# A change to a kernel

A Trainium2 kernel in raw Bass. Each change is traced through the code before it is run; then its result is given, and at the end why.

## The inputs

From the reference program:

~~~python
D_MODEL = 1024
BATCH = 1
SEQ = 256
DEPTH = 2
N_MIXERS = 2
HEAD_DIM = 64
MEM_LEN = 256
MEM_HEADS = 4
MIX_HEADS = D_MODEL // HEAD_DIM - MEM_HEADS
SWA_Q_HEADS = MIX_HEADS
SWA_KV_HEADS = MIX_HEADS // 4
WINDOW = 128
BLOCK = 128
DIFF_HEADS = MIX_HEADS // 2
DIFF_V_DIM = 2 * HEAD_DIM
N_EXPERTS = 64
TOP_K = 8
N_GROUPS = 8
TOPK_GROUPS = 4
EXPERT_HIDDEN = D_MODEL // 4
SHARED_HIDDEN = D_MODEL // 4
ROUTED_SCALE = 2.5
MOE_BLOCK = 256
DN_ALPHA = (2.0 * DEPTH) ** 0.25
DN_BETA = (8.0 * DEPTH) ** -0.25
LN_EPS = 1e-5
NEG = -1e30
kernel_name = 'hybrid_swa_sink_diffattn_memxattn_moe_deepnorm'
_drawn_inputs = setup_inputs
def setup_inputs(seed: int = 0) -> dict:
    key = jax.random.key(seed)
    ks = jax.random.split(key, 24)
    D = D_MODEL
    n_a = (DEPTH + 1) // 2
    n_b = DEPTH // 2
    sd = D ** -0.5
    nrm = lambda k, shape, scale: jax.random.normal(k, shape, jnp.float32) * scale
    qa, kva = SWA_Q_HEADS * HEAD_DIM, SWA_KV_HEADS * HEAD_DIM
    qb, vb = DIFF_HEADS * 2 * HEAD_DIM, DIFF_HEADS * DIFF_V_DIM
    mq = MEM_HEADS * HEAD_DIM
    w_in_a = jnp.concatenate([nrm(ks[0], (n_a, D, qa + kva), sd),
                              nrm(ks[1], (n_a, D, kva), sd * DN_BETA),
                              nrm(ks[2], (n_a, D, mq), sd)], axis=-1)
    w_in_b = jnp.concatenate([nrm(ks[3], (n_b, D, 2 * qb), sd),
                              nrm(ks[4], (n_b, D, vb), sd * DN_BETA),
                              nrm(ks[5], (n_b, D, mq), sd)], axis=-1)
    w_mem_kv = jnp.concatenate([nrm(ks[6], (DEPTH, D, mq), sd),
                                nrm(ks[7], (DEPTH, D, mq), sd * DN_BETA)], axis=-1)
    return {
        'x': nrm(ks[8], (BATCH, SEQ, D), 1.0),
        'mem': nrm(ks[9], (BATCH, MEM_LEN, D), 1.0),
        'w_in_a': w_in_a,
        'sinks': nrm(ks[10], (n_a, SWA_Q_HEADS), 0.5),
        'w_in_b': w_in_b,
        'lambda_qk': nrm(ks[11], (n_b, 4, HEAD_DIM), 0.1),
        'subln_g': 1.0 + nrm(ks[12], (n_b, DIFF_V_DIM), 0.02),
        'w_mem_kv': w_mem_kv,
        'w_out': nrm(ks[13], (DEPTH, D, D), sd * DN_BETA),
        'ln_g': 1.0 + nrm(ks[14], (DEPTH, 2, D), 0.02),
        'ln_b': nrm(ks[15], (DEPTH, 2, D), 0.02),
        'w_router': nrm(ks[16], (DEPTH, D, N_EXPERTS), sd),
        'router_bias': nrm(ks[17], (DEPTH, N_EXPERTS), 0.01),
        'w_gate': nrm(ks[18], (DEPTH, N_EXPERTS, D, EXPERT_HIDDEN), sd),
        'w_up': nrm(ks[19], (DEPTH, N_EXPERTS, D, EXPERT_HIDDEN), sd),
        'w_down': nrm(ks[20], (DEPTH, N_EXPERTS, EXPERT_HIDDEN, D), EXPERT_HIDDEN ** -0.5 * DN_BETA),
        'w_shared_gate': nrm(ks[21], (DEPTH, D, SHARED_HIDDEN), sd),
        'w_shared_up': nrm(ks[22], (DEPTH, D, SHARED_HIDDEN), sd),
        'w_shared_down': nrm(ks[23], (DEPTH, SHARED_HIDDEN, D), SHARED_HIDDEN ** -0.5 * DN_BETA),
    }
def setup_inputs(seed=0):
    import zlib
    import numpy as np
    out = dict(_drawn_inputs(seed))
    spreads = {}
    factors = {'sinks': 2.99, 'subln_g': 3.894}
    for name, (base, spread) in spreads.items():
        noise = np.random.default_rng([zlib.crc32(name.encode()), seed]).standard_normal(out[name].shape)
        drawn = base * np.exp(spread * noise) if base else spread * noise
        out[name] = __import__('jax').numpy.asarray(drawn.astype(out[name].dtype))
    for name, factor in factors.items():
        out[name] = (out[name] * factor).astype(out[name].dtype)
    return out
~~~

## The kernel

This version passes the check below. Parts that the changes do not touch are left out, as marked.

~~~python
import math
from contextlib import ExitStack
import numpy as np
import concourse.bass as bass
from concourse import mybir
F32 = mybir.dt.float32
BF16 = mybir.dt.bfloat16
F32R = mybir.dt.float32r
I32 = mybir.dt.int32
ALU = mybir.AluOpType
ACT = mybir.ActivationFunctionType
AX_X = mybir.AxisListType.X
P = 128
D = 1024
# ... lines 15 to 17 left out
DEPTH = 2
# ... lines 19 to 22 left out
NE = 64
NGROUP = 8
PER_GROUP = NE // NGROUP
TOPK_GROUPS = 4
HID = D // 4
# ... lines 28 to 31 left out
WINDOW = 128
KV_COLS = 2 * KV_HEADS * HD
KT = D // P
TT = SEQ // P
FT = HID // P
SLOTS = 64
TILE_SLOTS = SLOTS // TT
NO_SLOT = 1.0e6
RING = 4
PAIRS = NE // 2
UNROLL = RING // 2
MATRIX = KT * HID
REGION = 6
# ... lines 45 to 50 stand in the diff
RES_OCTET = RES_PAIR // OCT_PAIRS
HEADS_EARLY, HEADS_LATE = slice(0, 10), slice(10, 12)
MASKED = -1.0e32
BIG = 1.0e30
NBUF = 4
BATCH = 4
# ... lines 57 to 66 left out
def build_trunk(nc, x_in, xT_in, memT_in, w_in_a, sinks, w_in_b, lambda_qk, subln_g, w_mem_kv, w_out, ln_g, ln_b,
# ... lines 68 to 111 left out
    with ExitStack() as ctx:
        def sb(name, shape, dt=F32):
            return ctx.enter_context(nc.sbuf_tensor(name, shape, dt))
        named = {}
        def sem(name):
            if name not in named:
                named[name] = ctx.enter_context(nc.semaphore(name))
            return named[name]
# ... lines 120 to 129 left out
        work_at = nc.sbuf_base
# ... lines 131 to 133 left out
        def over(name, shape, at, dt=F32):
            return nc.alloc_sbuf_tensor_at(name, shape, dt, offset=at)
# ... lines 136 to 142 left out
        heads = over("heads", [P, TT, 768], xhalf_at + 8192)
        xg = work[:, 0:4096].rearrange("p (k s) -> p k s", k=KT)
# ... lines 145 to 155 stand in the diff
        scratch = acc[:].rearrange("p t n -> p (t n)")
# ... lines 157 to 164 left out
        ident_bf = sb("ident_bf", [P, P], BF16)
        ones = sb("ones", [P, P], BF16)
# ... lines 167 to 173 stand in the diff
        slots_in_tile = slot_no[:].rearrange("p (t s) -> p t s", s=TILE_SLOTS)
        lower = sb("lower", [P, NGROUP, NGROUP])
# ... lines 176 to 179 left out
        lamv = sb("lamv", [P, 8])
# ... lines 181 to 191 left out
        hsT = route[:].rearrange("p (f i) t e -> p f (i t e)", f=FT)
        top2 = sb("top2", [P, TT, NGROUP, 8])
        gsc = sb("gsc", [P, TT, NGROUP])
# ... lines 195 to 208 stand in the diff
        cmax = sb("cmax", [P, 1])
# ... lines 210 to 212 left out
        banks = [ctx.enter_context(nc.psum_tensor(f"bank{i}", [P, 512], F32)) for i in range(8)]
        yb = banks[0:2]
        sums = banks[4:8]
        up_bank, gate_bank = banks[2], banks[3]
        gather_bank = (0, 1, 2, 0, 1, 2, 0, 2)
        first_gather_bank = (0, 2, 1, 3, 0, 1, 2, 0)
        yend_bank = (yb[1][:, 0:256], gate_bank[:, 0:256])
# ... lines 220 to 228 left out
        def item_loads(it):
            l, name = it
            at = place_of[it]
# ... lines 232 to 252 left out
        def matrices(first, n=1):
# ... lines 254 to 322 left out
        def by_column(row):
            return row.rearrange("p (m k) -> p k m", k=KT)
        def by_chunk(row):
# ... lines 326 to 332 stand in the diff
        WARM = 17
        @block.sync
        def _(sp):
# ... lines 336 to 339 left out
            def load_part(it, part):
                dst, src = item_loads(it)[part]
                sp.dma_start(dst, src).then_inc(sem(f"landed_{it[1]}_{part}"), 16)
# ... lines 343 to 397 left out
            def last_up(l, units):
                sp.wait_ge(sem(f"hidden_{l}"), units)
                dst = matrices(matrix_at(1, 0, 1), 2).rearrange("p (e k n) -> p e k n", e=2, k=KT)
                src = w_up[l, PAIRS - 1].rearrange("p e (k n) -> p e k n", k=KT)
                for half in range(2):
                    ks = slice(half * KT // 2, (half + 1) * KT // 2)
                    sp.dma_start(dst[:, :, ks, :], src[:, :, ks, :]).then_inc(sem(f"up_landed{UNROLL + half}_{l}"), 16)
# ... lines 405 to 412 stand in the diff
                sp.sem_inc(sem(f"up_landed0_{l}"), 16)
                expert(l, 1, 0, 1)
            def load_up_apart(l):
                sp.dma_start(up_apart, by_k(w_up[l, 0, :, 0, :])).then_inc(sem(f"up_apart_{l}"), 16)
# ... lines 417 to 419 left out
            rows = [[(biasrow[:], router_bias.rearrange("(o a) b -> o a b", o=1).broadcast_to([P, DEPTH, NE])),
# ... lines 421 to 425 left out
            def load_rows(l):
                for dst, src in rows[l]:
                    sp.dma_start(dst, src).then_inc(sem("rows"), 16)
            def load_norm(n, extra):
                sp.wait_ge(sem(f"hidden_{n // 2}"), extra * PAIRS + (RES_PAIR + 1))
                row_pair(n)
            def row_pair(n):
                for i, w in enumerate((ln_g, ln_b)):
                    sp.dma_start(lnrow[:, i, :], w[n // 2, n % 2:n % 2 + 1, :].broadcast_to([P, D])).then_inc(sem(f"lnrow{n}"), 16)
            extra = None
            for l in range(DEPTH):
                for it in pre[l]:
                    if it[1] in before_it[l]:
                        used(sp, (l, before_it[l][it[1]]))
                    elif l > 0:
                        of_pair = 0 if place_of[it] >= REGION else 1
                        sp.wait_ge(sem(f"down_done_{l - 1}"), extra * NE + (NE - RING + 2 * of_pair + 2))
# ... lines 443 to 452 left out
                    if it == (0, "out0"):
                        load_rows(0)
                        for i, w in enumerate((ln_g, ln_b)):
                            sp.dma_start(lnrow[:, i, :], w[0, 0:1, :].broadcast_to([P, D])).then_inc(sem("lnrow0"), 16)
                        load_x()
                        pair(0, 0, 0, 2)
                    if it == (1, "in2"):
# ... lines 460 to 466 stand in the diff
                        for e in range(2):
# ... lines 468 to 538 left out
                with sp.If(extra > 0):
                    with sp.Fori(0, extra) as r:
# ... lines 541 to 544 left out
                            sp.sem_inc(sem(f"down_rest{e}_{l}"), 16)
# ... lines 546 to 551 stand in the diff
                            reload_down(l, before + UNROLL * i, i - 1, 1)
# ... lines 553 to 566 left out
            def store(t, cols):
                sp.dma_start(out[0, t * P:(t + 1) * P, cols], x[:, t, cols]).then_inc(sem("out"), 16)
# ... lines 569 to 577 left out
        def _(pool):
            made = sem("const")
            steps = 0
            def step(ins):
                nonlocal steps
                steps += 1
                ins.then_inc(made, 1)
                pool.wait_ge(made, steps)
            step(pool.memset(ident[:], 0.0))
            step(pool.affine_select(out=ident[:], in_=ident[:], compare_op=ALU.not_equal, fill=1.0, base=0,
                                    pattern=[[-1, P]], channel_multiplier=1))
            step(pool.tensor_copy(ident_bf[:], ident[:]))
            step(pool.memset(ones[:], 1.0))
            step(pool.affine_select(out=before[:], in_=ones[:], compare_op=ALU.is_gt, fill=0.0, base=0,
                                    pattern=[[1, P]], channel_multiplier=-1))
# ... lines 593 to 596 left out
            step(pool.affine_select(out=negdist[:], in_=negdist[:], compare_op=ALU.is_ge, fill=MASKED, base=P,
                                    pattern=[[-1, 2 * P]], channel_multiplier=1))
            step(pool.affine_select(out=negdist[:], in_=negdist[:], compare_op=ALU.is_ge, fill=MASKED,
                                    base=WINDOW - 1 - P, pattern=[[1, 2 * P]], channel_multiplier=-1))
# ... lines 601 to 610 stand in the diff
            step(pool.memset(eps[:], LN_EPS))
            assert steps == CONSTS
            for l in range(DEPTH):
                base = 0 if l == 0 else len(jobs[0])
# ... lines 615 to 661 left out
        def _(pe):
# ... lines 663 to 667 left out
            pe.wait_ge(sem("const"), IDENT)
# ... lines 669 to 677 left out
            def product(dst, pairs):
                for n, (a, b) in enumerate(pairs):
                    last = pe.matmul(dst, a, b, start=(n == 0), stop=(n == len(pairs) - 1))
                return last
# ... lines 682 to 685 left out
            for l in range(DEPTH):
# ... lines 687 to 874 left out
                        pe.wait_ge(sem("turned"), pbase + first_product(l, j))
# ... lines 876 to 885 left out
                    pe.wait_ge(sem("turned"), m0 + len(pair))
# ... lines 887 to 985 left out
                pe.wait_ge(sem("rows"), ROWS[l] * 16)
# ... lines 987 to 998 left out
                pe.wait_ge(sem("const"), CONSTS)
# ... lines 1000 to 1005 left out
                product(bank_at(g)[:, rank_columns[1]], [(ones[:], both)]).then_inc(sem("group"), 1)
# ... lines 1007 to 1009 left out
                def s_(name):
# ... lines 1011 to 1017 stand in the diff
                        if earlier:
                            chunk_out(O, earlier[-1])
                        if backs is None and k == 0:
                            pe.wait_ge(sem(f"shared_silu_{l}"), TT)
                        if backs is None and k in (1, 2):
                            pe.wait_ge(sem(f"shared_h_{l}"), k)
# ... lines 1024 to 1030 stand in the diff
                        for t in range(TT):
                            if backs is None and k == 0 and t == 1:
                                pe.wait_ge(sem("xhi"), TT * (l + 1))
                                pe.wait_ge(sem("xlo"), XLO * l + 2)
# ... lines 1035 to 1051 stand in the diff
                    b, first = j % 2, place == 0
                    pe.wait_ge(s_(f"gate_landed{2 * b}"), rs * 16 + 16)
                    if place == 1:
# ... lines 1055 to 1070 left out
                def up(U, j, rs, kept, r, place, by_halves=False):
                    b = j % 2
                    pe.wait_ge(s_("hT_ready"), U + 1)
                    pe.wait_ge(s_(f"up_landed{2 * b}"), rs * 16 + 16)
                    if not by_halves:
                        pe.wait_ge(s_(f"up_landed{2 * b + 1}"), rs * 16 + 16)
                    for e in range(2):
                        if kept:
                            pe.wait_ge(s_(f"kept_1{e}"), 16)
                    w = [up_view(b, e) for e in range(2)]
# ... lines 1081 to 1087 stand in the diff
                            pe.wait_ge(s_(f"up_landed{2 * b + 1}"), rs * 16 + 16)
                        for e in range(2):
                            last = pe.matmul(up_bank[slots_of(e), 0:HID], xg[:, k, slots_of(2 * j + e)], w[e][:, k, :],
                                             start=(k == 0), stop=(k == KT - 1))
                    last.then_inc(s_("hidden"), 1)
                def turn_h(U):
                    pe.wait_ge(s_("h_ready"), U + 1)
# ... lines 1095 to 1106 stand in the diff
                            w.append(resident_view(2, e))
                        else:
                            w.append(down_view(b, e))
                    pe.wait_ge(s_("hT_ready"), U + 2)
                    for half in range(2):
                        if half == 0:
                            pe.wait_ge(s_("xg_act"), 4 * gathers + 1)
                        else:
                            pe.wait_ge(s_("xg_dve"), 4 * gathers + 1)
                            pe.wait_ge(s_("back_ready"), turned + 1)
                            pe.wait_ge(s_("gcol_ready"), turned + 1)
# ... lines 1118 to 1135 stand in the diff
                    for e in range(2):
                        pe.wait_ge(s_(f"down_landed{2 * b + e}"), r * (STEPS * 16) + STEPS * 16)
                        w.append(down_view(b, e))
                    pe.wait_ge(s_("hT_ready"), U + 2)
                    for part, (dst, cols) in enumerate([(yb[0][:], slice(0, 512)), (yend_bank[0], slice(512, 768)),
# ... lines 1141 to 1143 left out
                                pe.wait_ge(s_(f"down_rest{e}"), r * 16 + 16)
# ... lines 1145 to 1183 stand in the diff
                    for q in ((), (0,), (1, 2, 3))[shared or 0]:
# ... lines 1185 to 1198 stand in the diff
                    for j in range(OCT_PAIRS):
                        unit(r, RES_OCTET, j, kept=(j == 0), kept_before=(j == 1))
                    with pe.Fori(RES_OCTET + 1, OCTETS - 1) as o:
                        for j in range(OCT_PAIRS):
                            unit(r, o, j)
# ... lines 1204 to 1210 stand in the diff
                    scatter_end(1).then_inc(s_("rounded"), 1)
                for n in (2, 0, 3, 1):
# ... lines 1213 to 1218 stand in the diff
            src = bank_at(G[0, f"k{n}"])
# ... lines 1220 to 1227 left out
        def _(act):
# ... lines 1229 to 1232 left out
            def copy(dst, src):
                return act.activation(dst, src, ACT.Copy)
            def scaled(dst, src):
                return act.activation(dst, src, ACT.Copy, scale=SCALE)
            for it, part in (((0, "in1"), 0), ((0, "in1"), 1), ((0, "in0"), 0), ((0, "in0"), 1)):
                dst, src = item_loads(it)[part]
                act.dma_start(dst, src).then_inc(sem(f"landed_{it[1]}_{part}"), 16)
# ... lines 1240 to 1242 left out
            for l in range(DEPTH):
# ... lines 1244 to 1299 left out
                        .then_inc(sem("turned"), 1)
# ... lines 1301 to 1347 left out
                def logit_exp(t):
                    g = G[l, f"logit{t}"]
                    filled(act, g)
                    act.activation(rsc[:, t, :], bank_at(g)[:, 0:NE], ACT.Exp, scale=-1.0).then_inc(read, 1)
# ... lines 1352 to 1358 left out
                def shared_out(t, r):
                    act.wait_ge(sem(f"shared_turned_{l}"), r * TT + (t + 1))
                    copy(hsT[:, :, t * P:(t + 1) * P], shared_hT.rearrange("p (f s) -> p f s", f=FT)).then_inc(sem(f"shared_hT_{l}"), 1)
                def s_(name):
                    return sem(f"{name}_{l}")
                def silu(U):
                    act.wait_ge(s_("gated"), U + 1)
                    act.activation(sg, gate_bank[:, 0:HID], ACT.Silu).then_inc(s_("silu"), 1)
# ... lines 1367 to 1408 stand in the diff
                act.sem_inc(s_("shared_hT"), 1)
                act.wait_ge(s_("routed"), 1)
# ... lines 1411 to 1419 stand in the diff
                    for j in range(OCT_PAIRS):
                        unit(r, OCTETS - 1, j, last=(j == OCT_PAIRS - 1), shared=j)
                act.activation(lamv[:, 7:8], eps[:], ACT.Sqrt)
                act.wait_ge(sem("x_summed"), l + 1)
                act.activation(passed, x[:, 1, :], ACT.Copy, scale=-1.0 / D, accum_out=mv[:, 1, 0:1]).then_inc(sem("mean_less"), 1)
                norm_std(2 * l + 1, 0)
                act.wait_ge(sem("mean_less"), l + 1)
                act.activation(passed, x[:, 1, :], ACT.Square, bias=mv[:, 1, 0:1], accum_out=mv[:, 1, 1:2]).then_inc(sem("stats"), 1)
                act.wait_ge(sem("stats"), TT * (2 * l + 1) + 2)
                act.activation(std[:, 1, :], mv[:, 1, 1:2], ACT.Sqrt, scale=1.0 / D, bias=eps[:]).then_inc(sem("std"), 1)
        @block.vector
        def _(dve):
# ... lines 1432 to 1438 left out
            def copy(dst, src):
                return dve.tensor_copy(dst, src)
# ... lines 1441 to 1462 left out
            for l in range(DEPTH):
# ... lines 1464 to 1493 left out
                    dve.wait_ge(sem("const"), CONSTS)
                else:
                    dve.wait_ge(sem("const"), CONSTS + GATE_STEPS + 1)
# ... lines 1497 to 1499 left out
                    dve.wait_ge(sem("rows"), ROWS[1] * 16)
# ... lines 1501 to 1599 left out
                dve.wait_ge(sem("rows"), ROWS[l] * 16)
# ... lines 1601 to 1631 left out
                def s_(name):
                    return sem(f"{name}_{l}")
                def equal(dst, slots, e, n, r):
                    dve.wait_ge(s_("slots_set"), r + 1)
                    shape = [P, TT, n, slots.shape[-1]]
# ... lines 1637 to 1645 stand in the diff
# ... lines 1646 to 1670 left out
                def gathered(O, bank_of_chunk=gather_bank):
# ... lines 1672 to 1730 stand in the diff
                    last_octet = True
                    for j in range(OCT_PAIRS):
# ... lines 1733 to 1778 left out
~~~

## The check

Each version is built for the chip and then run in the instruction-level simulator with its race detector on. The run must end, and the outputs must be finite and agree with the reference within bounds. A version can fail by a data race, a semaphore race, a deadlock, NaN or inf, wrong values, a read of memory that it has not written, or a refusal by the build. The simulator fills memory that was never written with NaN and refuses most reads of bytes that still belong to an earlier tile.

## Change 1, to the kernel above

~~~diff
--- before.py
+++ after.py
@@ -45,6 +45,8 @@
 STEPS = PAIRS // UNROLL
 OCTET = 8
 OCT_PAIRS = OCTET // 2
+QUAD = 4
+QUADS = NE // QUAD
 OCTETS = NE // OCTET
 RES_PAIR = 16
 RES_STEP = RES_PAIR // UNROLL
@@ -145,11 +147,10 @@
         hidrow = work[:, 4096:4352]
         hT = [work[:, c:c + 256].rearrange("p (f s) -> p f s", f=FT) for c in (4352, 4864)]
         sg = work[:, 4608:4864]
-        yhalf = over("yhalf", [P, 2, D], work_at + 4 * 5120, F32R)
         yend = [work[:, 5120 + c:5120 + c + 256] for c in (512, 768)]
         hot8 = over("hot8", [P, TT, OCTET * TILE_SLOTS], work_at + 4 * 7168, F32R)
-        back = [over(f"back{i}", [P, P], work_at + 4 * (8192 + P * i), F32R) for i in range(OCT_PAIRS)]
-        hot_tile = [over(f"hot_tile{i}", [P, TT, 2 * TILE_SLOTS], work_at + 4 * (8704 + 64 * i), BF16) for i in range(2)]
+        back = [over(f"back{i}", [P, TT, P], work_at + 4 * (8192 + TT * P * i), F32R) for i in range(OCT_PAIRS // 2)]
+        hot_tile = [over(f"hot_tile{i}", [P, TT, QUAD * TILE_SLOTS], work_at + 4 * (8704 + P * i), BF16) for i in range(2)]
         sgs = work[:, 3584:4096].rearrange("p (t n) -> p t n", t=TT)
         hsrow = work[:, 7680:8192].rearrange("p (t n) -> p t n", t=TT)
         shared_wd = acc[:]
@@ -167,7 +168,9 @@
         zeros = sb("zeros", [P, 512], BF16)
         before = sb("before", [P, P], BF16)
         negdist = over("negdist", [P, 2 * P], xhalf_at + 3072)
+        apart_at = nc.sbuf_base
         apart = sb("apart", [P, FT, D])
+        yhalf = [over(f"yhalf{t}", [P, 2, D], at, F32R) for t, at in enumerate((work_at + 4 * 5120, apart_at))]
         up_apart = work[:, 5120:7168].rearrange("p (k n) -> p k n", k=KT)
         iota0 = sb("iota0", [P, TT * TILE_SLOTS])
         slot_no = sb("slot_no", [P, TT * TILE_SLOTS])
@@ -195,14 +198,15 @@
         cmp1 = sb("cmp1", [P, TT, NGROUP, NGROUP])
         cmp2 = sb("cmp2", [P, TT, NGROUP, NGROUP])
         grank = sb("grank", [P, TT, NGROUP])
-        gmask = sb("gmask", [P, TT, NGROUP])
+        gmask = gsc
         goff = sb("goff", [P, TT, NGROUP])
         top8 = sb("top8", [P, TT, 8])
         chosen = sb("chosen", [P, TT, NE], BF16)
         gparts = sb("gparts", [P, TT, NE, 3], BF16)
         gcol = sb("gcol", [P, OCT_PAIRS])
-        own_block = sb("own_block", [P, 2 * TT, 3])
-        slot_parts = sb("slot_parts", [P, 2 * TT, 3])
+        own_block = sb("own_block", [P, TT, QUAD, 3])
+        slot_parts = cmp1[:].rearrange("p t g h -> p t (g h)")[:, :, 0:QUAD * 3]
+        gend = lamv[:, 5:6]
         gsum = sb("gsum", [P, TT])
         grec = sb("grec", [P, TT])
         rank = sb("rank", [P, TT, NE])
@@ -326,7 +330,7 @@
             return row.rearrange("p (k m) -> p k m", k=KT)
         block = ctx.enter_context(nc.Block())
         IDENT = 2
-        CONSTS = 15
+        CONSTS = 19
         GATE_STEPS = 6
         XLO = 3
         ROWS = (2, 5)
@@ -405,8 +409,9 @@
             def reload(l, units, i, b, kept=False):
                 reload_gate(l, units, i, b, kept)
                 reload_up(l, units, i, b, kept)
-            def next_down(l):
-                sp.dma_start(apart[:], w_down[l, 1, :, 1, :].rearrange("p (f n) -> p f n", f=FT)).then_inc(sem("down_apart"), 16)
+            def load_down_apart(l):
+                sp.dma_start(apart[:], w_down[l, 1, :, 1, :].rearrange("p (f n) -> p f n", f=FT)).then_inc(sem(f"up_apart_{l}"), 16)
+            def next_down_rest(l):
                 sp.sem_inc(sem(f"down_landed{RING - 1}_{l}"), 16)
                 expert(l, 1, RING - 1, 2)
             def next_up(l):
@@ -460,7 +465,8 @@
                         used(sp, (1, "in3"))
                         next_up(1)
                     if it == (l, "out1"):
-                        next_down(l)
+                        load_down_apart(l)
+                        next_down_rest(l)
                     if it == (l, "shared"):
                         expert(l, 0, 2, 1)
                     if it[1] == ("out0", "in2")[l]:
@@ -546,6 +552,7 @@
                         reload(l, before + 2, 0, 1)
                         reload_down(l, before + 1, 0, 0)
                         sp.wait_ge(sem(f"rounded_{l}"), r + 1)
+                        load_down_apart(l)
                         load_up_apart(l)
                         with sp.Fori(1, RES_STEP) as i:
                             reload(l, before + UNROLL * i + 1, i, 0)
@@ -601,10 +608,13 @@
             step(pool.iota(iota0[:], pattern=[[0, TT], [1, TILE_SLOTS]], base=1,
                            channel_multiplier=0, allow_small_or_imprecise_dtypes=True))
             step(pool.memset(own_block[:], 1.0))
-            step(pool.affine_select(out=own_block[:], in_=own_block[:], compare_op=ALU.is_ge, fill=0.0, base=0,
-                                    pattern=[[-TILE_SLOTS, 2 * TT], [0, 3]], channel_multiplier=1))
-            step(pool.affine_select(out=own_block[:], in_=own_block[:], compare_op=ALU.is_ge, fill=0.0, base=TILE_SLOTS - 1,
-                                    pattern=[[TILE_SLOTS, 2 * TT], [0, 3]], channel_multiplier=-1))
+            for first, block in ((0, own_block[:, 0]), (QUAD // 2, own_block[:, 1, 0:2]), (0, own_block[:, 1, 2:4])):
+                wide = block.shape[1]
+                row = first * TILE_SLOTS
+                step(pool.affine_select(out=block, in_=block, compare_op=ALU.is_ge, fill=0.0, base=-row,
+                                        pattern=[[-TILE_SLOTS, wide], [0, 3]], channel_multiplier=1))
+                step(pool.affine_select(out=block, in_=block, compare_op=ALU.is_ge, fill=0.0, base=row + TILE_SLOTS - 1,
+                                        pattern=[[TILE_SLOTS, wide], [0, 3]], channel_multiplier=-1))
             step(pool.memset(lower[:], 1.0))
             step(pool.affine_select(out=lower[:], in_=lower[:], compare_op=ALU.is_gt, fill=0.0, base=0,
                                     pattern=[[1, NGROUP], [-1, NGROUP]], channel_multiplier=0))
@@ -1011,7 +1021,7 @@
                     return sem(f"{name}_{l}")
                 def chunk_out(O, c):
                     pe.wait_ge(s_(("xg_act", "xg_dve")[c % 2]), 4 * O + c // 2 + 2)
-                def gather(O, backs, bank_of_chunk=gather_bank):
+                def gather(O, backs, bank_of_chunk=gather_bank, hTs=None):
                     pe.wait_ge(s_("hot8_ready"), O + 1)
                     for k in range(KT):
                         earlier = [c for c in range(k) if bank_of_chunk[c] == bank_of_chunk[k]]
@@ -1024,7 +1034,7 @@
                         if backs is None and k == KT // 2:
                             pe.wait_ge(sem("xlo"), XLO * (l + 1))
                         if k == 2 and backs is not None:
-                            pe.wait_ge(s_("hT_ready"), backs)
+                            pe.wait_ge(s_("hT_ready"), hTs)
                         if k == 1 and backs is not None:
                             pe.wait_ge(s_("back_ready"), backs + 1)
                             pe.wait_ge(s_("gcol_ready"), backs + 1)
@@ -1035,17 +1045,21 @@
                             last = product(banks[bank_of_chunk[k]][:, t * 256:(t + 1) * 256],
                                            [(xhalf[:, part, t, k * P:(k + 1) * P], hot8[:, t, :]) for part in range(2)])
                         last.then_inc(s_("gathered"), 1)
-                def turn_back(U, e, b):
-                    pe.wait_ge(s_("hot_ready"), U + 1)
-                    pe.wait_ge(s_("back_ready"), U + 1)
-                    pe.wait_ge(s_("gcol_ready"), U + 1)
-                    hots = hot_tile[b][:].rearrange("p t s -> p (t s)")
-                    product(banks[1][:, 128:140], [(hots, gparts[:, :, bass.ds(e, 2), :].rearrange("p t e i -> p t (e i)"))])
-                    pe.transpose(banks[1][:, 0:64].bitcast(BF16), hots, ident_bf[:]).then_inc(s_("hot_used"), 1)
+                def turn_back(Q, e, q):
+                    pe.wait_ge(s_("hot_ready"), Q + 1)
+                    pe.wait_ge(s_("back_ready"), Q + 1)
+                    pe.wait_ge(s_("gcol_ready"), Q + 1)
+                    for t in range(TT):
+                        hots = hot_tile[q][:, t, :]
+                        product(banks[1][:, P + 12 * t:P + 12 * t + 12],
+                                [(hots, gparts[:, t, bass.ds(e, QUAD), :].rearrange("p e i -> p (e i)"))])
+                        last = pe.transpose(banks[1][:, 64 * t:64 * t + 64].bitcast(BF16), hots, ident_bf[:])
+                    last.then_inc(s_("hot_used"), 1)
                 def slots_of(e, t=None):
                     first, n = (e * SLOTS, SLOTS) if t is None else (e * SLOTS + t * TILE_SLOTS, TILE_SLOTS)
                     return slice(first, first + n)
-                def rows_of(t, e=None):
+                def rows_of(odd, t, e=None):
+                    t = t ^ odd
                     first, n = (t * 2 * TILE_SLOTS, 2 * TILE_SLOTS) if e is None else ((2 * t + e) * TILE_SLOTS, TILE_SLOTS)
                     return slice(first, first + n)
                 def gate(U, O, j, rs, kept, place):
@@ -1081,7 +1095,7 @@
                     if kept:
                         w = [resident_view(1, e) for e in range(2)]
                     if place == 0:
-                        pe.wait_ge(s_("up_apart"), r * 16 + 16)
+                        pe.wait_ge(s_("up_apart"), r * 32 + 32)
                         w[0] = up_apart
                     for k in range(KT):
                         if by_halves and k == KT // 2:
@@ -1095,12 +1109,12 @@
                     for f in range(FT):
                         last = pe.transpose(hT_bank[:, f * P:(f + 1) * P], hidrow[:, f:HID:FT], ident[:])
                     last.then_inc(s_("h_turned"), 1)
-                def down(U, b, rs, gathers, turned, kept, is_apart):
+                def down(U, b, rs, gathers, turned, kept, is_apart, r):
                     w = []
                     for e in range(2):
                         pe.wait_ge(s_(f"down_landed{2 * b + e}"), rs * 16 + 16)
                         if is_apart and e == 1:
-                            pe.wait_ge(sem("down_apart"), (l + 1) * 16)
+                            pe.wait_ge(s_("up_apart"), r * 32 + 32)
                             w.append(apart)
                         elif kept and kept_down(l, e):
                             pe.wait_ge(s_(f"kept_2{e}"), 16)
@@ -1118,18 +1132,20 @@
                         for f in range(FT):
                             for t in range(TT):
                                 for e in range(2):
-                                    last = pe.matmul(yb[half][rows_of(t, e), :], hT[b][:, f, slots_of(e, t)],
+                                    last = pe.matmul(yb[half][rows_of(b, t, e), :], hT[b][:, f, slots_of(e, t)],
                                                      w[e][:, f, half * 512:half * 512 + 512], start=(f == 0), stop=(f == FT - 1))
                         last.then_inc(s_("down_done"), 1)
-                def scatter_half(half, b):
+                def scatter_half(half, q, odd, place_of_tile):
                     for n in range(2):
                         for t in range(TT):
-                            pe.matmul(sums[2 * t + half][:], back[b][rows_of(t), :],
-                                      yhalf[rows_of(t), n, half * 512:half * 512 + 512], start=False, stop=False)
+                            rows = rows_of(odd, t)
+                            pe.matmul(sums[2 * t + half][:], back[q][rows, t, :],
+                                      yhalf[place_of_tile[t]][rows, n, half * 512:half * 512 + 512], start=False, stop=False)
                 def scatter_end(i):
                     for t in range(TT):
-                        last = pe.matmul(sums[2 * t + 1][:, i * 256:(i + 1) * 256], back[OCT_PAIRS - 1][rows_of(t), :].bitcast(F32),
-                                         yend[i][rows_of(t), :], start=False, stop=False)
+                        rows = rows_of(1, t)
+                        last = pe.matmul(sums[2 * t + 1][:, i * 256:(i + 1) * 256], back[1][rows, t, :].bitcast(F32),
+                                         yend[i][rows, :], start=False, stop=False)
                     return last
                 def down_last(r, U, b):
                     w = []
@@ -1145,39 +1161,51 @@
                         for f in range(FT):
                             for t in range(TT):
                                 for e in range(2):
-                                    last = pe.matmul(dst[rows_of(t, e), :], hT[b][:, f, slots_of(e, t)], w[e][:, f, cols],
+                                    last = pe.matmul(dst[rows_of(b, t, e), :], hT[b][:, f, slots_of(e, t)], w[e][:, f, cols],
                                                      start=(f == 0), stop=(f == FT - 1))
                         if part == 1:
                             last.then_inc(s_("end_ready"), 1)
                         else:
                             last.then_inc(s_("down_done"), 1)
-                def scatter(U, b):
+                def scatter(U, q, odd, place_of_tile):
                     pe.wait_ge(s_("y_parted"), 2 * U + 2)
                     for half in range(2):
-                        scatter_half(half, b)
-                def unit(r, o, j, place=3, last=False, kept=False, kept_before=False, shared=None):
+                        scatter_half(half, q, odd, place_of_tile)
+                def scatter_quad(U, q):
+                    pe.wait_ge(s_("y_parted"), 2 * U + 2)
+                    for half in range(2):
+                        for t in range(TT):
+                            for n in range(2):
+                                pe.matmul(sums[2 * t + half][:], back[q][:, t, :], yhalf[t][:, n, half * 512:half * 512 + 512],
+                                          start=False, stop=False)
+                def unit(r, o, j, place=3, last=False, kept=False, kept_before=False, shared=None, early=False):
                     O = r * OCTETS + o
                     U = O * OCT_PAIRS + j
                     b = j % 2
                     rs = 2 * O + j // 2
+                    turned = 2 * O + (1, 1, 2, 2)[j]
                     if shared in (1, 2):
                         pe.wait_ge(sem(f"shared_hT_{l}"), r * TT + (shared + 1))
                     gate(U, O, j, rs, kept, place)
-                    if place == 0:
-                        pe.wait_ge(sem("const"), CONSTS + (GATE_STEPS + 1) * l + GATE_STEPS)
-                        turn_back(r * PAIRS, 0, 0)
                     if last:
-                        scatter(U - 2, j - 2)
-                        down(U - 1, 1 - b, 2 * O + (j - 1) // 2, O + 1, U + 1, False, False)
+                        scatter_quad(U - 2, 0)
+                        down(U - 1, 1 - b, 2 * O + (j - 1) // 2, O + 1, 2 * O + 2, False, False, r)
                         up(U, j, rs, kept, r, place, by_halves=True)
-                        scatter(U - 1, j - 1)
+                        scatter(U - 1, 1, 0, (0, 1))
                         turn_h(U)
                         down_last(r, U, b)
                         return
                     up(U, j, rs, kept, r, place)
-                    if place > 1:
-                        scatter(U - 2, (j - 2) % OCT_PAIRS)
-                    turn_back(U + 1, OCTET * o + 2 * j + 2, 1 - b)
+                    if place in (2, 3) and early:
+                        scatter(U - 2, 0, b, (0, 0))
+                    elif b == 1 and not early:
+                        scatter_quad(U - 2, 1 - j // 2)
+                    if place == 0:
+                        pe.wait_ge(sem("const"), CONSTS + (GATE_STEPS + 1) * l + GATE_STEPS)
+                    if b == 0:
+                        if place > 0:
+                            pe.wait_ge(s_("y_parted"), 2 * U - 2)
+                        turn_back(2 * O + j // 2, OCTET * o + 2 * j, j // 2)
                     turn_h(U)
                     if shared in (0, 1):
                         shared_turn(shared, r)
@@ -1185,14 +1213,14 @@
                         shared_down(q, r)
                     ahead = j == OCT_PAIRS - 1
                     if ahead:
-                        gather(O + 1, U + 2)
+                        gather(O + 1, turned, hTs=U + 2)
                     if place > 0:
-                        down(U - 1, 1 - b, 2 * O + (j - 1) // 2, O + 1 + ahead, U + 2, kept_before, place == 2)
+                        down(U - 1, 1 - b, 2 * O + (j - 1) // 2, O + 1 + ahead, turned, kept_before, place == 2, r)
                 pe.wait_ge(sem("xlo"), XLO * l + 1)
                 with pe.Fori(0, rounds) as r:
                     gather(r * OCTETS, None, first_gather_bank)
                     for j in range(OCT_PAIRS):
-                        unit(r, 0, j, place=j)
+                        unit(r, 0, j, place=j, early=True)
                     with pe.Fori(1, RES_OCTET) as o:
                         for j in range(OCT_PAIRS):
                             unit(r, o, j)
@@ -1204,7 +1232,7 @@
                     for j in range(OCT_PAIRS):
                         unit(r, OCTETS - 1, j, last=(j == OCT_PAIRS - 1), shared=(j if j < OCT_PAIRS - 1 else None))
                     pe.wait_ge(s_("y_parted"), r * (2 * PAIRS) + (2 * PAIRS - 1))
-                    scatter_half(0, OCT_PAIRS - 1)
+                    scatter_half(0, 1, 1, (0, 0))
                     pe.wait_ge(s_("y_first"), r * (2 * PAIRS) + 2 * PAIRS)
                     scatter_end(0)
                     pe.wait_ge(s_("y_parted"), r * (2 * PAIRS) + 2 * PAIRS)
@@ -1213,6 +1241,9 @@
                     pe.matmul(sums[n][:, 0:2], zeros[:, 0:P], zeros[:, 0:2], start=False, stop=True).then_inc(s_("summed"), 1)
         def by_expert(row):
             return row.rearrange("p (e t s) -> p t e s", t=TT, s=TILE_SLOTS)
+        def tile_rows(j):
+            half = P // TT
+            return [(slice(h * half, (h + 1) * half), h ^ j % 2, 2 * (j // 2) + (h ^ j % 2)) for h in range(2)]
         def by_tile(bank):
             return bank[:].rearrange("p (t e s) -> p t e s", t=TT, s=TILE_SLOTS)
         def kv_heads(eng, copy, n):
@@ -1367,42 +1398,48 @@
                 def hT_out(U, b):
                     act.wait_ge(s_("h_turned"), U + 1)
                     copy(hT[b], hT_bank.rearrange("p (f s) -> p f s", f=FT)).then_inc(s_("hT_ready"), 1)
-                def y_out(U, j):
-                    act.wait_ge(s_("gcol_ready"), U + 2)
+                def y_out(O, j, early):
+                    U = O * OCT_PAIRS + j
+                    act.wait_ge(s_("gcol_ready"), 2 * O + j // 2 + 2)
                     for half in range(2):
+                        part = slice(half * 512, half * 512 + 512)
                         act.wait_ge(s_("down_done"), 2 * U + half + 1)
-                        act.activation(yhalf[:, 0, half * 512:half * 512 + 512], yb[half][:], ACT.Copy, scale=gcol[:, j:j + 1])\
-                           .then_inc(s_("y_first"), 1)
+                        for rows, t, g in tile_rows(j):
+                            last = act.activation(yhalf[0 if early else t][rows, 0, part], yb[half][rows, :], ACT.Copy,
+                                                  scale=gcol[rows, g:g + 1])
+                        last.then_inc(s_("y_first"), 1)
                 def y_end(r, U):
-                    act.wait_ge(s_("gcol_ready"), U + 2)
                     act.wait_ge(s_("down_done"), 2 * U + 1)
-                    act.activation(yhalf[:, 0, 0:512], yb[0][:], ACT.Copy, scale=gcol[:, OCT_PAIRS - 1:OCT_PAIRS]).then_inc(s_("y_first"), 1)
+                    act.activation(yhalf[0][:, 0, 0:512], yb[0][:], ACT.Copy, scale=gend).then_inc(s_("y_first"), 1)
                     act.wait_ge(s_("end_ready"), r + 1)
-                    act.activation(yend[0], yend_bank[0], ACT.Copy, scale=gcol[:, OCT_PAIRS - 1:OCT_PAIRS]).then_inc(s_("y_first"), 1)
+                    act.activation(yend[0], yend_bank[0], ACT.Copy, scale=gend).then_inc(s_("y_first"), 1)
                 def gathered(O, bank_of_chunk=gather_bank):
                     for k in range(0, KT, 2):
                         act.wait_ge(s_("gathered"), KT * O + k + 2)
                         copy(by_expert(xg[:, k, :]), by_tile(banks[bank_of_chunk[k]])).then_inc(s_("xg_act"), 1)
-                def back_out(U, b):
-                    act.wait_ge(s_("hot_used"), U + 3)
-                    copy(back[b][:], banks[1][:, 0:64].bitcast(BF16)).then_inc(s_("back_ready"), 1)
-                def unit(r, o, j, first=False, last=False, shared=None):
+                def back_out(Q, q):
+                    act.wait_ge(s_("hot_used"), Q + 3)
+                    copy(back[q][:].rearrange("p t n -> p (t n)"), banks[1][:, 0:P].bitcast(BF16)).then_inc(s_("back_ready"), 1)
+                def unit(r, o, j, early=False, last=False, shared=None):
                     O = r * OCTETS + o
                     U = O * OCT_PAIRS + j
                     silu(U)
                     if last:
-                        y_out(U - 1, (j - 1) % OCT_PAIRS)
+                        y_out(O, j - 1, False)
                         hT_out(U, j % 2)
                         y_end(r, U)
                         return
-                    back_out(U + 1, (j + 1) % OCT_PAIRS)
+                    if j % 2 == 0:
+                        back_out(2 * O + j // 2, j // 2)
                     hT_out(U, j % 2)
                     if shared in (0, 1):
                         shared_out(shared, r)
                     if j == OCT_PAIRS - 1:
                         gathered(O + 1)
-                    if not first:
-                        y_out(U - 1, (j - 1) % OCT_PAIRS)
+                    if j > 0:
+                        y_out(O, j - 1, early and j < 3)
+                    elif not early:
+                        y_out(O - 1, OCT_PAIRS - 1, False)
                 act.sem_inc(s_("xg_act"), 1)
                 act.sem_inc(s_("back_ready"), 1)
                 act.sem_inc(s_("hT_ready"), 1)
@@ -1411,9 +1448,8 @@
                 rounds = act.value_load(nround_i[0:1, l:l + 1], min_val=0, max_val=3) + 1
                 with act.Fori(0, rounds) as r:
                     gathered(r * OCTETS, first_gather_bank)
-                    back_out(r * PAIRS, 0)
                     for j in range(OCT_PAIRS):
-                        unit(r, 0, j, first=(j == 0))
+                        unit(r, 0, j, early=True)
                     with act.Fori(1, OCTETS - 1) as o:
                         for j in range(OCT_PAIRS):
                             unit(r, o, j)
@@ -1637,9 +1673,16 @@
                     slots = slots.rearrange("p t (u s) -> p t u s", u=1).broadcast_to(shape)
                     ranks = rank[:, :, bass.ds(e, n)].rearrange("p t (e o) -> p t e o", o=1).broadcast_to(shape)
                     return dve.tensor_tensor(dst.rearrange("p t (e s) -> p t e s", e=n), slots, ranks, ALU.is_equal)
-                def one_hot(U, e, b, r):
-                    dve.wait_ge(s_("hot_used"), U + 1)
-                    equal(hot_tile[b][:], slots_in_tile, e, 2, r).then_inc(s_("hot_ready"), 1)
+                def one_hot(Q, e, q, r):
+                    dve.wait_ge(s_("hot_used"), Q + 1)
+                    dve.wait_ge(s_("slots_set"), r + 1)
+                    for t, place, first, n in ((0, 0, 0, QUAD), (1, 0, 2, 2), (1, 2, 0, 2)):
+                        shape = [P, n, TILE_SLOTS]
+                        slots = slots_in_tile[:, t, :].rearrange("p (u s) -> p u s", u=1).broadcast_to(shape)
+                        ranks = rank[:, t, bass.ds(e + first, n)].rearrange("p (e o) -> p e o", o=1).broadcast_to(shape)
+                        dst = hot_tile[q][:, t, place * TILE_SLOTS:(place + n) * TILE_SLOTS]
+                        last = dve.tensor_tensor(dst.rearrange("p (e s) -> p e s", e=n), slots, ranks, ALU.is_equal)
+                    last.then_inc(s_("hot_ready"), 1)
                 def one_hot8(O, e, r):
                     dve.wait_ge(s_("gathered"), KT * O + 1)
                     equal(hot8[:], slots_in_tile, e, OCTET, r).then_inc(s_("hot8_ready"), 1)
@@ -1672,59 +1715,67 @@
                     for k in range(1, KT, 2):
                         dve.wait_ge(s_("gathered"), KT * O + k + 2)
                         copy(by_expert(xg[:, k, :]), by_tile(banks[bank_of_chunk[k]])).then_inc(s_("xg_dve"), 1)
-                def slot_gates(U, j):
-                    dve.wait_ge(s_("back_ready"), U + 2)
-                    dve.scalar_tensor_tensor(out=slot_parts[:].rearrange("p b i -> p (b i)"), in0=banks[1][:, 128:140], scalar=1.0,
-                                             in1=own_block[:].rearrange("p b i -> p (b i)"), op0=ALU.mult, op1=ALU.mult,
-                                             accum_out=gcol[:, j:j + 1]).then_inc(s_("gcol_ready"), 1)
+                def slot_gates(Q, q):
+                    dve.wait_ge(s_("back_ready"), Q + 2)
+                    for t in range(TT):
+                        last = dve.scalar_tensor_tensor(out=slot_parts[:, t, :], in0=banks[1][:, P + 12 * t:P + 12 * t + 12], scalar=1.0,
+                                                        in1=own_block[:, t].rearrange("p e i -> p (e i)"), op0=ALU.mult, op1=ALU.mult,
+                                                        accum_out=gcol[:, 2 * q + t:2 * q + t + 1])
+                    last.then_inc(s_("gcol_ready"), 1)
                 def hidden(U):
                     dve.wait_ge(s_("silu"), U + 1)
                     dve.wait_ge(s_("hidden"), U + 1)
                     dve.tensor_tensor(hidrow, sg, up_bank[:, 0:HID], ALU.mult).then_inc(s_("h_ready"), 1)
-                def y_out(U, j):
-                    dve.wait_ge(s_("gcol_ready"), U + 2)
+                def y_out(O, j, early):
+                    U = O * OCT_PAIRS + j
+                    dve.wait_ge(s_("gcol_ready"), 2 * O + j // 2 + 2)
                     for half in range(2):
                         part = slice(half * 512, half * 512 + 512)
                         dve.wait_ge(s_("y_first"), 2 * U + half + 1)
-                        dve.scalar_tensor_tensor(out=yhalf[:, 1, part], in0=yb[half][:], scalar=gcol[:, j:j + 1],
-                                                 in1=yhalf[:, 0, part].bitcast(F32), op0=ALU.mult, op1=ALU.subtract)\
-                           .then_inc(s_("y_parted"), 1)
+                        for rows, t, g in tile_rows(j):
+                            y = yhalf[0 if early else t]
+                            last = dve.scalar_tensor_tensor(out=y[rows, 1, part], in0=yb[half][rows, :], scalar=gcol[rows, g:g + 1],
+                                                            in1=y[rows, 0, part].bitcast(F32), op0=ALU.mult, op1=ALU.subtract)
+                        last.then_inc(s_("y_parted"), 1)
                 def y_end(U):
-                    dve.wait_ge(s_("gcol_ready"), U + 2)
                     dve.wait_ge(s_("y_first"), 2 * U + 1)
-                    dve.scalar_tensor_tensor(out=yhalf[:, 1, 0:512], in0=yb[0][:], scalar=gcol[:, OCT_PAIRS - 1:OCT_PAIRS],
-                                             in1=yhalf[:, 0, 0:512].bitcast(F32), op0=ALU.mult, op1=ALU.subtract)\
+                    dve.scalar_tensor_tensor(out=yhalf[0][:, 1, 0:512], in0=yb[0][:], scalar=gend,
+                                             in1=yhalf[0][:, 0, 0:512].bitcast(F32), op0=ALU.mult, op1=ALU.subtract)\
                        .then_inc(s_("y_parted"), 1)
                     dve.wait_ge(s_("down_done"), 2 * U + 2)
-                    dve.tensor_scalar(yend[1], yend_bank[1], gcol[:, OCT_PAIRS - 1:OCT_PAIRS], None, ALU.mult).then_inc(s_("y_parted"), 1)
-                def unit(r, o, j, first=False, last=False):
+                    dve.tensor_scalar(yend[1], yend_bank[1], gend, None, ALU.mult).then_inc(s_("y_parted"), 1)
+                def unit(r, o, j, early=False, last=False):
                     O = r * OCTETS + o
                     U = O * OCT_PAIRS + j
-                    b = j % 2
                     if last:
-                        y_out(U - 1, (j - 1) % OCT_PAIRS)
+                        y_out(O, j - 1, False)
+                        for rows, t, g in tile_rows(j):
+                            dve.tensor_copy(gend[rows], gcol[rows, g:g + 1])
                         hidden(U)
                         dve.memset(hsrow, 0.0).then_inc(s_("shared_rest"), 1)
                         dve.tensor_scalar(slot_no[:], slot_no[:], float(TILE_SLOTS), None, ALU.add).then_inc(s_("slots_set"), 1)
                         one_hot8(O + 1, 0, r + 1)
-                        one_hot(U + 1, 0, 0, r + 1)
+                        one_hot(2 * O + 2, 0, 0, r + 1)
                         y_end(U)
                         return
-                    one_hot(U + 1, OCTET * o + 2 * j + 2, 1 - b, r)
+                    if j % 2 == 1:
+                        one_hot(2 * O + j // 2 + 1, OCTET * o + 2 * j + 2, 1 - j // 2, r)
                     hidden(U)
-                    slot_gates(U + 1, (j + 1) % OCT_PAIRS)
+                    if j % 2 == 0:
+                        slot_gates(2 * O + j // 2, j // 2)
                     if j == 0 and not last_octet:
                         one_hot8(O + 1, OCTET * o + OCTET, r)
                     if j == OCT_PAIRS - 1:
                         gathered(O + 1)
-                    if not first:
-                        y_out(U - 1, (j - 1) % OCT_PAIRS)
+                    if j > 0:
+                        y_out(O, j - 1, early and j < 3)
+                    elif not early:
+                        y_out(O - 1, OCT_PAIRS - 1, False)
                 with dve.Fori(0, rounds) as r:
                     last_octet = False
                     gathered(r * OCTETS, first_gather_bank)
-                    slot_gates(r * PAIRS, 0)
                     for j in range(OCT_PAIRS):
-                        unit(r, 0, j, first=(j == 0))
+                        unit(r, 0, j, early=True)
                     with dve.Fori(1, OCTETS - 1) as o:
                         for j in range(OCT_PAIRS):
                             unit(r, o, j)
~~~

### Trace

1. The hunks in order:
- Constants: `QUAD` and `QUADS` added.
- Work overlays: `yhalf` leaves. `back` becomes 2 tiles of [P,2,128] F32R; `hot_tile` becomes 2 of [P,2,128] BF16.
- `apart_at` added; `yhalf` becomes two tiles, at work+5120 and over `apart`.
- `gmask = gsc`; `slot_parts` sits in `cmp1`; `gend` is `lamv[:, 5:6]`; `own_block` is [P,2,4,3].
- `CONSTS` goes from 15 to 19.
- SP: the `apart` load now counts on `up_apart_{l}` and is repeated each extra round.
- Pool: six selects on `own_block` replace two.
- PE: `gather`, `turn_back`, `rows_of`, `up`, `down`, the scatters and `unit`.
- Helper `tile_rows`.
- ACT: `y_out`, `y_end`, `back_out`, `unit`.
- DVE: `one_hot`, `slot_gates`, `y_out`, `y_end`, `gend`, `unit`.

2. Overlay bytes. `back` covers words 8192..8448 and 8448..8704. Each `hot_tile` is 2*128*2 = 512 B = 128 words, giving 8704..8832 and 8832..8960. The old end was 8832. Does `work` reach 8960? Its allocation is left out, so this stays unresolved. Private tensors otherwise barely change: `own_block` grows 48 B, `gmask` and `slot_parts` free more.

3. `apart` is FT*D = 2048 words and `yhalf[1]` is 2*1024 words, an exact fit. `apart_at` is taken immediately before `sb("apart", ...)`.

4. Pool count. Two selects become 3*2 = 6, so 15+4 = 19, matching `CONSTS`. Block t=0 keeps expert i at rows 32i..32i+31. For t=1, experts 0,1 start at row 64 (`QUAD // 2` * 32) and experts 2,3 at row 0.

5. Does every producer share that row layout? `one_hot` tuples (0,0,0,4), (1,0,2,2), (1,2,0,2) put experts 2,3 of tile 1 in columns 0:64 and experts 0,1 in 64:128. `down` writes `rows_of(b, t, e)`: for b=1, tile 0 goes to rows 64:128 and tile 1 to 0:64. `tile_rows(0)` is (0:64, t0, g0), (64:128, t1, g1); `tile_rows(3)` is (0:64, t1, g3), (64:128, t0, g2). All agree.

6. Bank 1 in `turn_back`. Gates go to words 128:140 and 140:152, transposes to 0:64 and 64:128. Each product is a single matmul, so the Trainium skill's PSUM page rule that a start clears only bits across the bank loses no partial sum. `back_out` reads 0:128 as 256 bf16 values into a 256-element `back[q]`. Shapes agree.

7. Does `turn_back` overwrite results still being read from bank 1? At unit U with b=0, the last `down` is pair U-2, and the wait is `y_parted` 2U-2 = 2(U-2)+2. For U=0, bank 1 held gathered chunks; `gate` reads from every chunk of xg, and its chunk waits lie in partly omitted lines. In later octets the preceding `down` of unit 3 waits `xg_act` and `xg_dve` at 4*gathers+1, which drains all chunks. This closes for the steady state.

8. Counters. Q=0: `back_out` waits `hot_used` 3; Q=1: 4. `one_hot` of Q waits Q+1, releasing the buffer of Q-2. With `back_ready` starting at 1, quad 2O gives 2O+2 and quad 2O+1 gives 2O+3. `turned+1` is 2O+2 for j=0,1 and 2O+3 for j=2,3. At j=3 `gather` asks 2O+3 and hT 4O+5 = U+2, the count after `turn_h(U)`.

9. Does the new order deadlock? Unit j=2: DVE issued `one_hot(2O+1)` in its unit 1, so `hot_ready` holds. PE's `y_parted` 2U-2 comes from DVE unit 1, which needs the pair's `down`, issued in PE unit 1. ACT then runs silu, `back_out`, `hT_out`; DVE runs hidden, `slot_gates`. PE has issued `up` before `turn_back`, so hidden is not blocked. At the next octet's j=0, PE waits for pair 2's `y_out`, in DVE unit 3, following a `down` in PE unit 3. No cycle.

10. First octet and `apart`. Pairs 0 and 1 write `yhalf[0]` only, since unit j passes `early and j < 3`: pair 2 gets False. `apart` is read by the down of pair 1 in PE unit 2. Pair 2's `y_out` waits its `down_done`, issued in PE unit 3. So the overlay write follows the weight read. Early scatters of pairs 0 and 1 use (0,0) with odd 0 and 1, matching.

11. Reuse of `yhalf`. Pair 1 early writes after its down, issued after `scatter(U-2)` of pair 0. Pair 2 writes after its down, issued behind the scatter of pair 1. Octet 1, j=1: `scatter_quad(U-2, 1)` reads pairs 2,3, then `down` of pair 0 follows. j=3 handles quad 0 in the same way. Matmuls complete in program order, as the TensorE page states, so `down_done` carries the reads.

12. Overwrite of `back`. `back_out` of quad 2O+2 into `back[0]` waits a `turn_back` in PE unit j=0 of the next octet; its last reader, `scatter_quad(..., 0)`, was in unit 3. `back[1]` is read in the next unit 1 and rewritten in unit 2. Closed. `gcol` columns 0,1 are rewritten at j=0, while pair 3 uses 2,3; columns 2,3 are rewritten at j=2 after DVE consumed pair 3's `y_first`.

13. Tail. `scatter_quad(U-2, 0)`, `down` of pair 2, `scatter(U-1, 1, 0, (0, 1))`, then the last pair in `yhalf[0]` with `rows_of(1, t)`. Writes of `yhalf[0]` and `yend` wait for `down_done` or `end_ready` behind that scatter. Quad 1 is counted once per row.

14. `gend` is copied without its own increment. Is it ordered with ACT? DVE issues `hidden(U)` next, raising `h_ready`; PE `turn_h`, ACT `hT_out`, `down_last` and `down_done` follow before ACT reads. Strict FIFO issue on DVE alone does not prove completion, and the VectorE page warns about same-engine reads with nothing between. Here hidden, memset, an add and one-hots intervene, several with semaphores whose chain returns to DVE. The same reliance appears in the several-piece `last.then_inc` groups. A failure would need the detector to reject in-order completion on one engine.

15. Semaphore `up_apart`: two DMAs give 32, and both waits ask r*32+32. The DMA page warns of intermediate counts; only the full total is used. Extra loads follow `rounded` r+1, raised by the final scatter. Neither load depends on its own consumers in that round.

16. Layer 1 load of `apart` at `(1, "out1")`: may it overtake layer 0's last reads of `yhalf[1]`? A `down_done` 62 wait alone would be too early. But `used(sp, (1, "in3"))`, before `next_up(1)`, requires layer 1's projection, behind layer 0's scatters on PE. The order of `pre[1]` is left out; if that used-wait or out1's own predecessor wait comes first, this closes.

17. Aliases. `slot_parts` takes 12 of 64 columns per tile in `cmp1`, both DVE scratch. `gmask` over `gsc` and column 5 of `lamv` depend on omitted readers; no printed line reads column 5. Operands beginning at row 64 keep the same quadrant on both inputs and the scalar.

18. Weighing: no printed line gives a certain fault. The riskiest new access is `yhalf[1]` over `apart`, closed within a round by pair 2's `down_done` wait and across rounds by `rounded`. Residual risk is a race through the layer 1 load, `gend` or the work extent. The forecast is a pass.

Verdict before the run: it passes the check (chance of passing: 75 in 100).

### Result

The version passed the check. It also gave the right result on a Trainium2 chip.

## Why change 1 passed

A near version failed with a data race:

~~~text
PsumBankConflict: PSUM bank conflict (core 0): PE WRITE(bank1) and the earlier DVE READ(bank1) both use PSUM bank 1, partitions 0-31, and nothing orders them: the earlier instruction is DVE instruction #218 and engine PE is only synchronized with DVE instructions through #215.
[cut]
~~~

From that version to this one:

~~~diff
--- before.py
+++ after.py
@@ -1204,4 +1204,6 @@
                         pe.wait_ge(sem("const"), CONSTS + (GATE_STEPS + 1) * l + GATE_STEPS)
                     if b == 0:
+                        if place > 0:
+                            pe.wait_ge(s_("y_parted"), 2 * U - 2)
                         turn_back(2 * O + j // 2, OCTET * o + 2 * j, j // 2)
                     turn_h(U)
~~~

`yb = banks[0:2]`, so bank 1 holds the second half of each `down` result. `turn_back` writes its gate products and transposes into that same bank. In a non-early unit with `b == 0` no scatter comes first, because `scatter_quad` runs only for `b == 1`.

At U = 4 the last result is pair 2, from `down` in unit 3. DVE's unit 3 runs `one_hot`, `hidden` and `gathered`, and only then `y_out(O, j - 1, ...)`. The waits on `hot_ready`, `back_ready` and `gcol_ready` are therefore met before bank 1 has been read. The added `pe.wait_ge(s_("y_parted"), 2 * U - 2)` asks for 6 = 2*2 + 2, which is both halves of pair 2. It covers ACT too, since each DVE half waits on `y_first`.

The near version lacks only this wait. Its message names a PE write and DVE read #218 in bank 1, with order only through #215. That likely fits #215 as the last `gathered` copy, two half-0 reads, then the first half-1 read. The deciding rule is in the message, and the PSUM page states it too: different engines must be ordered per bank and quadrant.

In the early octet, units 2 and 3 scatter first and wait for the same count.

The trace in hindsight. Step 7 decided it: the last `down` before a `b == 0` unit is pair U-2, and 2U-2 = 2(U-2)+2. Step 9 rightly shows that the wait adds no cycle. Step 18 ranks `yhalf[1]` over `apart` as riskiest, while the near version broke at bank 1, which step 7 had closed. Steps 2, 16 and 17 rested partly on left-out lines (extent of `work`, order of `pre[1]`, other readers of the aliases), and step 7 did for the first unit. The pass settles these for the checker's run, as well as step 14's doubt over `gend` and the grouped increments. The right result on the chip supports the run there but does not prove those orders on every schedule.

To carry over. When a change thins out scatters whose wait also guarded a shared PSUM bank, find for every remaining PE write to that bank the wait that covers the last DVE and ACT read, unit by unit including the first of the next octet.
